# A change to a kernel

A Trainium2 kernel in raw Bass. Each change is traced through the code before it is run; then its result is given, and at the end why.

## The inputs

From the reference program:

~~~python
D_MODEL = 1024
BATCH = 1
SEQ = 256
DEPTH = 1
D_MIX = D_MODEL
HEAD_DIM = 64
G_WIDTH = D_MIX // 4
R_WIDTH = 3 * D_MIX // 8
M_WIDTH = D_MIX - G_WIDTH - R_WIDTH
G_HEADS = G_WIDTH // HEAD_DIM
R_HEADS = R_WIDTH // HEAD_DIM
M_HEADS = M_WIDTH // HEAD_DIM
CHUNK = 128
W_LORA = 64
A_LORA = 64
G_LORA = 128
CONV_K = 3
G_PROJ = 2 * G_WIDTH
R_PROJ = 3 * R_WIDTH + W_LORA + A_LORA + G_LORA
M_PROJ = 4 * M_WIDTH + 4 * M_HEADS
P_IN = G_PROJ + R_PROJ + M_PROJ
N_EXPERTS = 32
TOP_K = 4
D_FF = D_MODEL
SWIGLU_LIMIT = 7.0
SWIGLU_ALPHA = 1.702
MOE_BLOCK = 256
LN_EPS = 1e-5
RWKV_GN_EPS = 64e-5
DEEPNORM_ALPHA = (2 * DEPTH) ** 0.25
DEEPNORM_BETA = (8 * DEPTH) ** -0.25
kernel_name = 'hybrid_gmlp_rwkv7_mlstm_moe_encoder'
~~~

The reference program's inputs, by name, type and shape:

~~~text
x: float32 [1, 256, 1024]
w_in: float32 [1, 1024, 3480]
gmlp_ln_g: float32 [1, 256]
gmlp_ln_b: float32 [1, 256]
gmlp_ws: float32 [1, 4, 128, 128]
gmlp_bs: float32 [1, 4, 128]
rwkv_mu: float32 [1, 2, 1408]
rwkv_w0: float32 [1, 2, 384]
rwkv_w2: float32 [1, 2, 64, 384]
rwkv_a0: float32 [1, 2, 384]
rwkv_a2: float32 [1, 2, 64, 384]
rwkv_g2: float32 [1, 128, 384]
rwkv_k_k: float32 [1, 384]
rwkv_k_a: float32 [1, 384]
rwkv_r_k: float32 [1, 6, 64]
rwkv_ln_g: float32 [1, 384]
rwkv_ln_b: float32 [1, 384]
mlstm_conv_w: float32 [1, 3, 768]
mlstm_conv_b: float32 [1, 768]
mlstm_gate_b: float32 [1, 24]
mlstm_ln_g: float32 [1, 384]
w_out: float32 [1, 1024, 1024]
ln1_g: float32 [1, 1024]
ln1_b: float32 [1, 1024]
router_w: float32 [1, 1024, 32]
router_b: float32 [1, 32]
exp_w1: float32 [1, 32, 1024, 2048]
exp_b1: float32 [1, 32, 2048]
exp_w2: float32 [1, 32, 1024, 1024]
exp_b2: float32 [1, 32, 1024]
ln2_g: float32 [1, 1024]
ln2_b: float32 [1, 1024]
~~~

## The kernel

This version passes the check below. Parts that the changes do not touch are left out, as marked.

~~~python
import numpy as np
import concourse.bass as bass
from concourse import mybir
from contextlib import ExitStack
P = 128
D = 1024
S = 256
KD = D // P
NCH = S // P
HD = 64
RH = 6
RW = RH * HD
NP = RH // 2
GW = 256
NE = 32
TOPK = 4
SLOTS = 64
AHEAD = 8
MAXPASS = S // SLOTS
F = 1024
R0 = 512
M0 = R0 + 3 * RW + 256
PIN = M0 + 4 * RW + 24
LEVELS = (2, 4, 8, 16, 32, 64)
KAPPA = float(np.exp(-0.5))
ALPHA = 2.0 ** 0.25
LN_EPS = 1e-5
GN_EPS = 64e-5
BIG = 1e30
C_ID, C_BONE = 0, 128
C_MASK2 = 256
C_GM = C_MASK2 + 512
C_X2 = C_GM + 2 * len(LEVELS) * P
C_HSEL = C_X2 + 2 * P
C_SELM = C_HSEL + 2
C_ONES = C_SELM + RH * P
C_IOTA = C_ONES + P
NCONST = C_IOTA + P
def constants():
# ... lines 40 to 44 left out
    for d in range(2):
        before = (row < col) if d == 0 else (row > col)
        c[:, C_MASK2 + 256 * d:C_MASK2 + 256 * d + P] = before
        c[:, C_MASK2 + 256 * d + P:C_MASK2 + 256 * d + 256] = before | (row == col)
        late, early = (row, col) if d == 0 else (col, row)
        for n, m in enumerate(LEVELS):
            off = (late // (2 * m) == early // (2 * m)) & (late // m % 2 == 1) & (early // m % 2 == 0)
            o = C_GM + (d * len(LEVELS) + n) * P
            c[:, o:o + P] = off | (row == col)
        late, early = early, late
# ... lines 55 to 62 left out
ROWS = {}
# ... lines 64 to 68 left out
NROWS = _n
T_TILES = ([("C", 0, "v", 2), ("C", 128, "wa", 0), ("C", 256, "gd", 0)]
# ... lines 71 to 73 left out
MU_COL = {"r": 0, "k": 3, "v": 6, "wa": 9, "gd": 10}
NR = 11
NT = len(T_TILES)
PIECES = {"C": (R0 + 1024, 384, 2), "A": (R0, 512, 3), "B": (R0 + 512, 512, 4), "D": (M0, 512, 5),
          "E": (M0 + 512, 256, 0), "F": (M0 + 768, 384, 1), "G": (M0 + 1152, 408, 0), "H": (0, 512, 1)}
FILLS = ((0, 2, 0), (0, 3, 1), (1, 2, 0), (1, 3, 1), (0, 0, 2), (0, 1, 0), (1, 0, 2), (1, 1, 0))
OUT_ORDER = ((0, 1), (5, 6), (7, 2), (3, 4))
TOK_TILES = [(p, c) for p in "FGH" for c in range(NCH)]
def encoder_kernel(nc, t, out, dbg=None):
    f32 = mybir.dt.float32
    i32 = mybir.dt.int32
    ALU = mybir.AluOpType
    ACT = mybir.ActivationFunctionType
    X = mybir.AxisListType.X
    ctx = ExitStack()
    with ctx:
        def sem(name):
            return ctx.enter_context(nc.semaphore(name))
        SLOT = 4096
        ring = ctx.enter_context(nc.sbuf_tensor("ring", [P, 6 * SLOT], f32))
        POOLN = 28620
        pool_t = ctx.enter_context(nc.sbuf_tensor("pool", [P, POOLN], f32))
        bank = [ctx.enter_context(nc.psum_tensor(f"bank{i}", [P, 512], f32)) for i in range(8)]
        npass_i = ctx.enter_context(nc.sbuf_tensor("npass_i", [P, 1], i32))
        top = [0]
        def carve(n):
            o = top[0]
            top[0] += n
            assert top[0] <= POOLN, top[0]
            return o
        def view(o, *shape):
            n = int(np.prod(shape))
            a = pool_t[:, o:o + n]
            names = "abcd"[:len(shape)]
            if len(shape) == 1:
                return a
            return a.rearrange(f"p ({' '.join(names)}) -> p {' '.join(names)}",
                               **{k: v for k, v in zip(names[1:], shape[1:])})
        def rview(slot, o, *shape):
            n = int(np.prod(shape))
            a = ring[:, slot * SLOT + o:slot * SLOT + o + n]
            names = "abcd"[:len(shape)]
            if len(shape) == 1:
                return a
            return a.rearrange(f"p ({' '.join(names)}) -> p {' '.join(names)}",
                               **{k: v for k, v in zip(names[1:], shape[1:])})
        def pview(b, o, *shape):
            n = int(np.prod(shape))
            a = bank[b][:, o:o + n]
            names = "abcd"[:len(shape)]
            if len(shape) == 1:
                return a
            return a.rearrange(f"p ({' '.join(names)}) -> p {' '.join(names)}",
                               **{k: v for k, v in zip(names[1:], shape[1:])})
        def spread(a, n):
            return a.unsqueeze(len(a.shape)).broadcast_to(list(a.shape) + [n])
        cst = view(carve(NCONST), NCONST)
        x_tok = view(carve(2048), NCH, D)
        o_xT = carve(2048)
        xT = view(o_xT, KD, S)
        o_grp = carve(2048)
        grp = view(o_grp, NCH, D)
        pcol = view(carve(NROWS), NROWS)
        o_s = carve(1536)
# ... lines 138 to 169 left out
        pbuf = view(carve(768), 2, 384)
        sq = rview(4, 3840, NCH * 2, HD)
        gcolm = view(carve(2 * NCH * RH), 2, NCH, RH)
        emt = view(carve(NCH * RH * 2), 2, NCH, RH)
        gam = view(carve(4), 2, 2)
        own = view(carve(11), 11)
        sref = view(carve(4), 2, NCH)
        den = view(carve(4), 2, NCH)
        rec = view(carve(4), 2, NCH)
        bsum = view(carve(NCH * RH), NCH, RH)
        mix_top = top[0]
        sgq = view(o_grp, 6, S)
        kkraw = rview(4, 0, NP, S)
        kksq = rview(4, 768, NP, S)
        orw = view(o_vT, NCH, 2, HD)
        hm = view(o_vT + 256, NCH, 2, HD)
        ntmp = view(o_vT + 512, 2, NCH, HD)
        row0 = view(o_xT, 2, S)
        row1 = view(o_xT + 512, 2, S)
        row2 = view(o_xT + 1024, 2, S)
        row3 = view(o_xT + 1536, 2, S)
        prow = view(o_grp, P)
        wsraw = view(o_grp + 128, 4, P)
        nqT = rview(2, 0, 2, 4, 256)
        mpT = rview(2, 2048, 2, 4, 256)
        xm = rview(3, 0, 2, 4, P)
        oT = rview(3, 3584, NCH, P)
        xmT = rview(3, 1024, 2, 4, P)
        gm = rview(3, 2048, 2, 4, P)
        bktok = rview(3, 3072, 2, 2, P)
        srel = rview(4, 0, 2, S)
        s_exc = rview(4, 512, 2, S)
        e_inc = rview(4, 1024, 2, S)
        gsq = rview(3, 3584, NCH, GW)
        e_inv = rview(4, 1536, 2, S)
        kdir = rview(4, 2048, 2, S)
        tmpk = rview(4, 2560, 2, S)
        rrk = rview(4, 3072, S)
        kka = rview(4, 3328, S)
        kds = rview(4, 3584, S)
        ar_ = [rview(5, 1024 * b, 2, NCH, 2, P) for b in range(2)]
        ktz = [rview(5, 2048 + 512 * h, 2, NCH, P) for h in range(2)]
        btz = [rview(5, 3072 + 512 * h, 2, NCH, P) for h in range(2)]
        wout = [rview(h, 0, KD, 512) for h in range(2)]
        ln4 = view(o_s, 4, D)
        top[0] = o_m
        rw = view(carve(KD * NE), KD, NE)
        rb = view(carve(NE), NE)
        lg = view(carve(NCH * NE), NCH, NE)
        mx = view(carve(NCH * 8), NCH, 8)
        mgt = view(carve(NCH * NE), NCH, NE)
        meq = view(carve(NCH * NE), NCH, NE)
        mcum = view(carve(NCH * NE), NCH, NE)
        msk = view(carve(NCH * NE), NCH, NE)
        gates = view(carve(NCH * NE), NCH, NE)
        al_id = view(carve(P), P)
        posm = view(carve(NCH * (NE * MAXPASS + 1)), NCH, NE * MAXPASS + 1)
        gatex = view(carve(NCH * (NE * MAXPASS + 1)), NCH, NE * MAXPASS + 1)
# ... lines 228 to 243 left out
        assert top[0] <= POOLN
        w1s = [rview(q, 0, 2, 2 * F) for q in range(4)]
        w2s = [rview(4 + h, 0, 4, D) for h in range(2)]
        assert top[0] + SLOT <= POOLN
        w1x = [view(o, 2, 2 * F) for o in (top[0], o_s, o_xT)]
        ident = cst[:, C_ID:C_ID + P]
        bones = cst[:, C_BONE:C_BONE + P]
        ones = cst[:, C_ONES:C_ONES + P]
        hsel = cst[:, C_HSEL:C_HSEL + 2]
        def mask2(d):
            return cst[:, C_MASK2 + 256 * d:C_MASK2 + 256 * d + 256]
        def tri(d, inclusive):
            o = C_MASK2 + 256 * d + P * inclusive
            return cst[:, o:o + P]
        def gmask(d, n):
            o = C_GM + (d * len(LEVELS) + n) * P
            return cst[:, o:o + P]
        def par(name, i):
            return pcol[:, ROWS[name] + i:ROWS[name] + i + 1]
        LNO = {"gg": (0, GW), "gb": (GW, GW), "rg": (2 * GW, RW), "rb": (2 * GW + RW, RW),
# ... lines 264 to 267 left out
        s_small = sem("small_weights_loaded")
# ... lines 269 to 291 left out
        s_bon = sem("bonus_products_ready")
        s_prod = sem("products_done")
        s_prev = sem("products_evacuated")
        s_gps = sem("x2T_ready")
# ... lines 296 to 299 left out
        s_xn = sem("level_update_done")
        s_bk = sem("bk_transposed")
        s_bkev = sem("bk_evacuated")
        s_w = sem("w_done")
        s_wev = sem("w_evacuated")
# ... lines 305 to 361 left out
        s_one = sem("ones_ready")
        s_qk = sem("qk_ready")
        s_gtr2 = sem("tokens_transposed")
        s_htr = sem("hidden_transposed")
# ... lines 366 to 391 left out
        def row_bc(a):
            return a.unsqueeze(0).broadcast_to([P, a.shape[0]])
        block = ctx.enter_context(nc.Block())
        NPAR = 11
        @block.sync
        def _(sp):
            def load_piece(p):
                c0, n, slot = PIECES[p]
                sp.dma_start(rview(slot, 0, KD, n), w_in[:, :, c0:c0 + n]).then_inc(s_piece[p], 16)
            sp.dma_start(x_tok, x_d).then_inc(s_x, 16)
            load_piece("C")
# ... lines 403 to 417 left out
            def load_slot(e, q, odd):
                if q < 4:
                    src = ew1[e][q]
                    if q < 3 and odd:
                        sp.dma_start(w1x[q], src).then_inc(s_slotx[q], 16)
                    else:
                        sp.dma_start(w1s[q], src).then_inc(s_slot[q], 16)
                else:
                    sp.dma_start(w2s[q - 4], ew2[e][q - 4]).then_inc(s_slot[q], 16)
            def first_parts(e, it, odd):
                for q in range(3):
                    sp.wait_ge(s_w1, it * 4 + (q - 7))
                    load_slot(e, q, odd)
            def last_parts(e, it):
                sp.wait_ge(s_w1, it * 4)
                load_slot(e, 3, False)
                for q in range(4, 6):
                    sp.wait_ge(s_w2, it * 2 + (q - 5))
                    load_slot(e, q, False)
            def from_second(it0):
                with sp.Fori(0, AHEAD // 2) as e2:
                    for odd in range(2):
                        e = e2 * 2 + odd
                        first_parts(e + 2, it0 + e + 2, odd)
                        last_parts(e + 1, it0 + e + 1)
                last_parts(AHEAD + 1, it0 + (AHEAD + 1))
                with sp.Fori(AHEAD // 2, NE // 2 - 1) as e2:
                    for odd in range(2):
                        e = e2 * 2 + odd
                        first_parts(e + 2, it0 + e + 2, odd)
                        last_parts(e + 2, it0 + e + 2)
# ... lines 449 to 451 left out
            sp.wait_ge(s_grp, 7)
            for i, name in enumerate(("ln1_g", "ln1_b")):
                sp.dma_start(ln4[:, i], row_bc(t[name][0])).then_inc(s_late, 16)
            sp.dma_start(rw, t["router_w"][0].rearrange("(k p) e -> p k e", p=P)).then_inc(s_late, 16)
# ... lines 456 to 477 left out
            sp.wait_ge(s_gts, npass * NE)
            for i, name in enumerate(("ln2_g", "ln2_b")):
                sp.dma_start(ln4[:, 2 + i], row_bc(t[name][0])).then_inc(s_late2, 16)
            for c in range(NCH):
# ... lines 482 to 485 left out
        def _(act):
            A = nc.scalar.activation
# ... lines 488 to 504 left out
            for g in range(4):
                act.wait_ge(s_xtr, g + 1)
                A(xT[:, 2 * g:2 * g + 2, :], pview(g, 0, 2, S), ACT.Copy).then_inc(s_xev, 1)
            def base_of(i):
                act.wait_ge(s_proj, i + 1)
                if i >= 2:
                    act.wait_ge(s_shift, i - 1)
                piece, col, kind, j = T_TILES[i]
                if i < NR:
                    if i == 0:
                        act.wait_ge(s_pev, 2)
                    m = MU_COL[kind] + (j if kind in "rkv" else 0)
                    A(base[:, i % 2], bank[i % 4][:, 0:S], ACT.Copy, scale=own[:, m:m + 1]).then_inc(s_base, 1)
                else:
                    A(base[:, i % 2], bank[i % 4][:, 0:S], ACT.Identity, bias=par("cb", j),
                      scale=par("cw", 6 + j)).then_inc(s_base, 1)
            def z_sigmoids(pt):
                act.wait_ge(s_z, pt + 1)
                b = 4 + 2 * (pt % 2)
                for d in range(2):
                    A(sigw[:, pt, d], bank[b][:, S * d:S * d + S], ACT.Sigmoid, bias=par("w0", 3 * d + pt))
                    last = A(icl[:, pt, d], bank[b + 1][:, S * d:S * d + S], ACT.Sigmoid,
                             bias=par("a0", 3 * d + pt))
                last.then_inc(s_sig, 1)
            for i in range(NR):
                base_of(i)
                if i == 3:
                    act.wait_ge(s_shift, 2)
                    A(wa[0:64], wa[0:64], ACT.Tanh).then_inc(s_lora, 1)
                if i == 4:
                    act.wait_ge(s_shift, 3)
                    A(gd, gd, ACT.Sigmoid).then_inc(s_lora, 1)
            z_sigmoids(0)
            z_sigmoids(1)
            base_of(11)
            base_of(12)
            z_sigmoids(2)
            base_of(13)
            base_of(14)
            act.wait_ge(s_kmx, 2)
            A(kk, kk, ACT.Sqrt).then_inc(s_kkd, 1)
            act.wait_ge(s_vtr, 1)
            A(vtok[:, 0], bank[4][:, 0:RW], ACT.Copy)
            A(vtok[:, 1], bank[5][:, 0:RW], ACT.Copy).then_inc(s_vev, 1)
            base_of(15)
            base_of(16)
            act.wait_ge(s_vtr, 2)
            A(gate_r[:, 0], bank[6][:, 0:RW], ACT.Copy)
            A(gate_r[:, 1], bank[7][:, 0:RW], ACT.Copy).then_inc(s_vev, 1)
            act.wait_ge(s_shift, NT)
            A(sgq, qk, ACT.Sigmoid).then_inc(s_silu, 1)
            for j in range(4):
# ... lines 557 to 559 left out
                if piece == "F":
                    A(mv[:, c, :, 0:HD], b[:, 0:RW].rearrange("p (h e) -> p h e", h=RH), ACT.Copy).then_inc(s_base, 1)
                else:
                    A(osig[:, c], b[:, 0:RW], ACT.Sigmoid)
                    A(gt[:, c], b[:, RW:RW + 24], ACT.Copy).then_inc(s_base, 1)
            def inv_root(which):
                roots[0] += 1
                act.wait_ge(s_var, roots[0])
                v = stat[which][1]
                A(v, v, ACT.Ln).then_inc(s_ach, 1)
                achain[0] += 1
                act.wait_ge(s_ach, achain[0])
                A(v, v, ACT.Exp, scale=-0.5).then_inc(s_std, 1)
            def key_scales(pt):
                if pt:
                    act.wait_ge(s_bon, pt)
                A(rrk, rT[:, pt], ACT.Copy, scale=par("rk", pt))
                A(kka, kT[:, pt], ACT.Copy, scale=par("ka", pt)).then_inc(s_ksc, 1)
            def decay_exps(pt):
                act.wait_ge(s_rel, pt + 1)
                A(e_inv, srel, ACT.Exp, scale=KAPPA)
                A(e_inc, srel, ACT.Exp, scale=-KAPPA)
                A(gam[:, pt % 2], gam[:, pt % 2], ACT.Exp, scale=-KAPPA)
                A(s_exc, s_exc, ACT.Exp, scale=-KAPPA).then_inc(s_exp, 1)
            act.wait_ge(s_kk2, 1)
            key_scales(0)
            decay_exps(0)
            for j in (4, 5):
                act.wait_ge(s_proj, NT + j + 1)
                A(gel[:, j - 4], bank[(NT + j) % 4][:, 0:512], ACT.Gelu).then_inc(s_base, 1)
            act.wait_ge(s_grow, 1)
            A(row1[0:6], row1[0:6], ACT.Exp, scale=-1.0).then_inc(s_ach, 1)
            act.wait_ge(s_ach, 1)
            A(row1[0:6], row1[0:6], ACT.Ln, bias=1.0).then_inc(s_gact, 1)
            def factors(h):
                act.wait_ge(s_arg, h + 1)
                A(ebuf, ebuf, ACT.Exp, scale=-1.0).then_inc(s_de, 1)
            for pt in range(NP):
                for d in range(2):
                    act.wait_ge(s_bk, 2 * pt + d + 1)
                    for h in range(2):
                        hc = slice(HD * h, HD * h + HD)
                        last = A(bktok[:, d, :, hc], pview(4 * d + 2, 0, 2, 2, P)[:, :, h, hc], ACT.Copy)
                    last.then_inc(s_bkev, 1)
                for d in range(2):
                    act.wait_ge(s_x2, 2 * pt + d + 1)
                    A(xm[:, d], pview(1 + 4 * d, 0, 4, P), ACT.Copy).then_inc(s_xup, 1)
                for n in range(len(LEVELS)):
                    for d in range(2):
                        act.wait_ge(s_xn, 12 * pt + 2 * n + d + 1)
                        if n < len(LEVELS) - 1:
                            A(xm[:, d], pview(1 + 4 * d, 0, 4, P), ACT.Copy)
                        A(xmT[:, d], pview(2 + 4 * d, 0, 4, P), ACT.Copy).then_inc(s_xup, 1)
                    if n == 0 and pt:
                        inv_root("r")
                    if n == 1:
                        if pt == 0:
                            act.wait_ge(s_gcol, 1)
                            A(emt, emt, ACT.Exp, scale=-1.0).then_inc(s_gcev, 1)
# ... lines 619 to 627 left out
                for step in range(2):
                    for d in range(2):
                        c = d if step == 0 else 1 - d
                        act.wait_ge(s_w, 4 * pt + 2 * step + d + 1)
                        A(wbuf[:, d, c::2], pview(4 * d + 1, 0, 2, HD), ACT.Copy).then_inc(s_wev, 1)
                    for d in range(2):
                        c = d if step == 0 else 1 - d
                        act.wait_ge(s_u, 4 * pt + 2 * step + d + 1)
                        A(ubuf[:, d, c::2], pview(4 * d + 2, 256, 4, HD)[:, c::2], ACT.Copy).then_inc(s_uev, 1)
                    if step == 0:
                        for d in range(2):
                            act.wait_ge(s_h, 2 * pt + d + 1)
                            for h in range(2):
                                hp = slice(HD * h, HD * h + HD)
                                last = A(hst[hp, d, hp], bank[4 * d][hp, 0:HD], ACT.Copy, scale=gam[hp, pt % 2, d:d + 1])
                            last.then_inc(s_hev, 1)
                        if pt == NP - 1:
                            inv_root("m")
                act.wait_ge(s_o, pt + 1)
                A(oT, pview(3, 0, NCH, P), ACT.Copy).then_inc(s_oTe, 1)
            for g in range(3):
                act.wait_ge(s_gT, g + 1)
                A(xT[:, 2 * g:2 * g + 2, :], pview(g, 0, 2, S), ACT.Copy).then_inc(s_gTe, 1)
            inv_root("r")
            act.wait_ge(s_gT, 4)
            A(xT[:, 6:8, :], pview(3, 0, 2, S), ACT.Copy).then_inc(s_gTe, 1)
            def wide_root(n):
                act.wait_ge(s_var2, n)
                v = mvar[:, (n - 1) % 2, 1:2]
                achain[0] += 1
                A(v, v, ACT.Ln).then_inc(s_ach, 1)
                act.wait_ge(s_ach, achain[0])
                A(v, v, ACT.Exp, scale=-0.5).then_inc(s_std2, 1)
            for c in range(NCH):
                wide_root(c + 1)
                for q in range(2):
                    act.wait_ge(s_x1t, 2 * c + q + 1)
                    A(xT[:, 4 * q:4 * q + 4, P * c:P * c + P], pview(2 * c + q, 0, 4, P), ACT.Copy).then_inc(s_x1e, 1)
            act.wait_ge(s_rexp_in, 1)
            for c in range(NCH):
                last = A(gates[:, c], lg[:, c], ACT.Exp, bias=small[:, c:c + 1])
            last.then_inc(s_rexp, 1)
            act.wait_ge(s_gath, 1)
            A(xsr, bank[7][:, :], ACT.Copy).then_inc(s_xsr, 1)
            act.wait_ge(s_gtr2, 1)
            A(xs, pview(7, 0, 4, P), ACT.Copy).then_inc(s_xs, 1)
            act.wait_ge(s_moe, 2)
            npass = act.value_load(npass_i[0:1, 0:1], min_val=1, max_val=MAXPASS)
            with act.Fori(0, npass) as p:
                with act.Fori(0, NE) as e:
                    it = p * NE + e
                    act.wait_ge(s_gts, it + 1)
                    A(gT, bank[6][:, 0:S], ACT.Copy).then_inc(s_gtev, 1)
                    act.wait_ge(s_hg, it + 1)
                    A(sg, hr, ACT.Sigmoid, scale=1.702).then_inc(s_hs, 1)
                    act.wait_ge(s_gath, it + 2)
                    A(xsr, bank[7][:, :], ACT.Copy).then_inc(s_xsr, 1)
                    act.wait_ge(s_htr, it + 1)
                    A(hT, pview(4, 0, 4, P), ACT.Copy).then_inc(s_htev, 1)
                    act.wait_ge(s_gtr2, it + 2)
                    A(xs, pview(7, 0, 4, P), ACT.Copy).then_inc(s_xs, 1)
                    act.wait_ge(s_w2, it * 2 + 2)
                    A(ysb, bank[6][:, :], ACT.Copy).then_inc(s_yev, 1)
            wide_root(3)
            wide_root(4)
        @block.tensor
        def _(pe):
            mm = nc.tensor.matmul
            tr = nc.tensor.transpose
            pe.wait_ge(s_cst, 16)
            pe.wait_ge(s_x, 16)
            for g in range(4):
                for k in range(2):
                    for c in range(NCH):
                        last = tr(pview(g, 0, 2, S)[:, k, P * c:P * c + P],
                                  x_tok[:, c, P * (2 * g + k):P * (2 * g + k + 1)], ident)
                last.then_inc(s_xtr, 1)
            pe.wait_ge(s_par, 16 * NPAR)
            tr(bank[4][:, 0:NROWS], prow[0:NROWS, :], ident[0:NROWS, 0:NROWS])
            for g in range(4):
                last = tr(bank[5][:, P * g:P * g + P], wsraw[:, g], ident)
            last.then_inc(s_ptr, 1)
            pe.wait_ge(s_xev, 4)
            loaded = []
            def piece_ready(p):
                if p not in loaded:
                    pe.wait_ge(s_piece[p], 16)
                    loaded.append(p)
            def bank_free(i):
                if i >= 4:
                    if i - 4 < NT:
                        pe.wait_ge(s_shift, i - 3)
                    else:
                        pe.wait_ge(s_base, i - 3)
            def t_tile(i):
                p, col, _, _ = T_TILES[i]
                piece_ready(p)
                bank_free(i)
                w = rview(PIECES[p][2], 0, KD, PIECES[p][1])
                for k in range(KD):
                    last = mm(bank[i % 4][:, 0:S], w[:, k, col:col + P], xT[:, k], start=(k == 0), stop=(k == KD - 1))
                last.then_inc(s_proj, 1)
            def tok_tile(j):
                p, c = TOK_TILES[j]
                piece_ready(p)
                bank_free(NT + j)
                n = PIECES[p][1]
                w = rview(PIECES[p][2], 0, KD, n)
                for k in range(KD):
                    last = mm(bank[(NT + j) % 4][:, 0:n], xT[:, k, P * c:P * c + P], w[:, k, :],
                              start=(k == 0), stop=(k == KD - 1))
                last.then_inc(s_proj, 1)
            def z_tiles(pt):
                b = 4 + 2 * (pt % 2)
                if pt == 2:
                    pe.wait_ge(s_sig, 1)
                for d in range(2):
                    mm(bank[b][:, S * d:S * d + S], lora2[0:64, d, P * pt:P * pt + P], wa[0:64], start=True, stop=True)
                for d in range(2):
                    last = mm(bank[b + 1][:, S * d:S * d + S], lora2[64:128, d, P * pt:P * pt + P], wa[64:128],
                              start=True, stop=True)
                last.then_inc(s_z, 1)
# ... lines 750 to 763 left out
            mm(bank[7][:, 0:S], bones, kf[:, 512:768], start=True, stop=True).then_inc(s_ss, 1)
            t_tile(13)
            t_tile(14)
            pe.wait_ge(s_sig, 3)
            for c in range(NCH):
                for pt in range(NP):
                    last = tr(bank[4 + c][:, P * pt:P * pt + P], vT[:, pt, P * c:P * c + P], ident)
            last.then_inc(s_vtr, 1)
            t_tile(15)
            t_tile(16)
            pe.wait_ge(s_kmx, 2)
            pe.wait_ge(s_lora, 2)
            for c in range(NCH):
                last = mm(bank[6 + c][:, 0:RW], gd[:, P * c:P * c + P], g2, start=True, stop=True)
            last.then_inc(s_vtr, 1)
            for j in range(6):
                tok_tile(j)
            pe.wait_ge(s_base, NT + 4)
            pe.wait_ge(s_vev, 1)
            for k in range(4):
                for c in range(NCH):
                    last = tr(bank[4 + k // 2][0:RH, S * (k % 2) + P * c:S * (k % 2) + P * c + P],
                              gt[:, c, RH * k:RH * k + RH], ident)
            last.then_inc(s_gtr, 1)
            def m_rows(h):
                if h:
                    pe.wait_ge(s_pt, h)
                for d in range(2):
                    last = mm(bank[3][:, S * d:S * d + S], cst[0:RH, C_SELM + P * h:C_SELM + P * h + P],
                              row1[0:RH, d], start=True, stop=True)
                last.then_inc(s_mb, 1)
            def scores(h):
                pe.wait_ge(s_arg, h + 1)
                hp = slice(HD * (h % 2), HD * (h % 2) + HD)
                for sc in range(NCH):
                    last = mm(bank[3][:, S * sc:S * sc + S], qk[hp, 3 + h // 2, P * sc:P * sc + P], qk[hp, h // 2],
                              start=True, stop=True)
                last.then_inc(s_sc, 1)
            def weigh(h):
                pe.wait_ge(s_pt, h + 1)
                pe.wait_ge(s_bev, h // 2 + 1)
                if h:
                    pe.wait_ge(s_hn, h)
                nd = pview(7, 0, 2, NCH, 65)
                for d, c, parts in ((0, 0, ((0, 0),)), (0, 1, ((0, P), (1, S))),
                                    (1, 0, ((0, 0), (1, P))), (1, 1, ((1, S),))):
                    for n, (sc, col) in enumerate(parts):
                        last = mm(nd[:, d, c], pbuf[:, d, col:col + P], mv[:, sc, h], start=(n == 0),
                                  stop=(n == len(parts) - 1))
                last.then_inc(s_pv, 1)
            def gate_cols():
                pe.wait_ge(s_grow, 2)
                for kind, r in ((0, row3), (1, row0)):
                    for d in range(2):
                        for c in range(NCH):
                            i = 12 * (2 * kind + d) + RH * c
                            tr(bank[7][:, i:i + RH], r[0:RH, d, P * c:P * c + P], ident[0:RH, 0:RH])
            def scans_turned(pt):
                pe.wait_ge(s_oTe, pt + 1)
                pe.wait_ge(s_hn, 2 * pt + 2)
                for c in range(NCH):
                    last = tr(bank[7][:, P * c:P * c + P], oT[:, c], ident)
                last.then_inc(s_ot, 1)
            def bonus_sums(pt):
                if pt:
                    pe.wait_ge(s_oev, pt)
                pe.wait_ge(s_bon, pt + 1)
                for c in range(NCH):
                    last = mm(bank[7][:, 64 + 2 * c:66 + 2 * c], bon[:, pt, P * c:P * c + P], hsel, start=True, stop=True)
                last.then_inc(s_bs, 1)
            pe.wait_ge(s_base, NT + 6)
            pe.wait_ge(s_vev, 2)
            pe.wait_ge(s_grow, 1)
            pe.wait_ge(s_qk, 1)
            pe.wait_ge(s_one, 1)
            pe.wait_ge(s_msk_c, 16)
            for pt in range(NP):
                ar = ar_[pt % 2]
                pe.wait_ge(s_ops, pt + 1)
                for n, (d, f, b) in enumerate(FILLS):
                    h = f % 2
                    if f == 1:
                        pe.wait_ge(s_prev, 8 * pt + 1 + 2 * d)
                    for c in range(NCH):
                        last = mm(pview(4 * d + b, 0, 2, 256)[:, c], (ktz, btz)[f // 2][h][:, d, c],
                                  ar[:, d, c].rearrange("p a t -> p (a t)"), start=True, stop=True)
                    last.then_inc(s_prod, 1)
                    if n == 3 and pt:
                        scans_turned(pt - 1)
                for d in range(2):
                    pe.wait_ge(s_prev, 8 * pt + 5 + 2 * d)
                    for h in range(2):
                        tr(pview(4 * d + 2, 0, 2, 2, P)[:, 0, h], btz[h][:, d, d], ident)
                        last = tr(pview(4 * d + 2, 0, 2, 2, P)[:, 1, h], ktz[h][:, d, d], ident)
                    last.then_inc(s_bk, 1)
                for d in range(2):
                    pe.wait_ge(s_gps, 2 * pt + d + 1)
                    for j in range(4):
                        last = tr(pview(1 + 4 * d, 0, 4, P)[:, j], xmT[:, d, j], ident)
                    last.then_inc(s_x2, 1)
                for n in range(len(LEVELS)):
                    for d in range(2):
                        pe.wait_ge(s_xup, 14 * pt + 2 * n + d + 1)
                        if n == 0:
                            pe.wait_ge(s_prev, 8 * pt + 6 + 2 * d)
                        for j in range(4):
                            last = mm(pview(4 * d, 0, 4, P)[:, j], mpT[:, d, j, 0:P], xm[:, d, j], start=True, stop=True)
                        last.then_inc(s_a, 1)
                    if n == 1:
                        if pt == 0:
# ... lines 874 to 876 left out
                    for d in range(2):
                        pe.wait_ge(s_g, 12 * pt + 2 * n + d + 1)
                        if n == 0:
                            pe.wait_ge(s_bkev, 2 * pt + d + 1)
                        for j in range(4):
                            if n < len(LEVELS) - 1:
                                mm(pview(1 + 4 * d, 0, 4, P)[:, j], xmT[:, d, j], gm[:, d, j], start=True, stop=True)
                            last = mm(pview(2 + 4 * d, 0, 4, P)[:, j], gm[:, d, j], xmT[:, d, j], start=True, stop=True)
# ... lines 885 to 892 left out
                    if n == 4:
                        weigh(2 * pt + 1)
                    if n == 5 and pt == NP - 1:
                        pe.wait_ge(s_gv, 1)
                        for g in range(4):
# ... lines 898 to 900 left out
                def v_of(c, h):
                    return vtok[:, c, HD * (2 * pt + h):HD * (2 * pt + h) + HD]
                for step in range(2):
                    for d in range(2):
# ... lines 905 to 908 left out
                        if step == 1:
                            mm(w[:, 0:P], ar[:, d, c, 0], hst[:, d], start=True, stop=False)
                        for h in range(2):
                            last = mm(w[:, HD * h:HD * h + HD], nqT[:, d, 2 * h + c, 0:P], v_of(c, h), start=(step == 0),
# ... lines 913 to 923 left out
                    if step == 0:
                        for d in range(2):
                            pe.wait_ge(s_uev, 4 * pt + d + 1)
                            for h in range(2):
                                hp = slice(HD * h, HD * h + HD)
                                mm(bank[4 * d][hp, 0:HD], bktok[:, d, 0, hp], ubuf[:, d, 2 * h + d], start=True, stop=False)
                                last = mm(bank[4 * d][hp, 0:HD], bktok[:, d, 1, hp], v_of(d, h), start=False, stop=True)
                            last.then_inc(s_h, 1)
                pe.wait_ge(s_uev, 4 * pt + 4)
                if pt == NP - 1:
                    pe.wait_ge(s_grp, 5)
                for c in range(NCH):
                    for d in range(2):
# ... lines 937 to 940 left out
                        for h in range(2):
                            j = 2 * h + c
                            mm(bank[3][HD * h:HD * h + HD, P * c:P * c + P], v_of(c, h), nqT[:, d, j, P:2 * P],
                               start=False, stop=False)
                    last = mm(bank[3][:, P * c:P * c + P], hst[:, 1 - c], ar[:, 1 - c, c, 1], start=False, stop=True)
                last.then_inc(s_o, 1)
            pe.wait_ge(s_wout, 32)
            for g, (ka, kb) in enumerate(OUT_ORDER):
                pe.wait_ge(s_grp, 7 if g == 3 else 6)
                for n, k in enumerate((ka, kb)):
                    for c in range(NCH):
                        last = tr(pview(g, 0, 2, S)[:, n, P * c:P * c + P], grp[:, c, P * k:P * k + P], ident)
                last.then_inc(s_gT, 1)
                if g == 2:
# ... lines 955 to 971 left out
            for c in range(NCH):
                pe.wait_ge(s_x1, c + 1)
                for q in range(2):
                    for k in range(4):
                        last = tr(pview(2 * c + q, 0, 4, P)[:, k], x_tok[:, c, P * (4 * q + k):P * (4 * q + k + 1)], ident)
                    last.then_inc(s_x1t, 1)
                for k in range(KD):
# ... lines 979 to 993 left out
            def gather_rows():
                for c in range(NCH):
                    for hf in range(2):
                        last = mm(bank[7][SLOTS * hf:SLOTS * hf + SLOTS, :], sel[:, c], x_tok[:, c, 512 * hf:512 * hf + 512],
                                  start=(c == 0), stop=(c == NCH - 1))
                last.then_inc(s_gath, 1)
            def gather_turn(n):
                pe.wait_ge(s_xsr, n)
                for j in range(4):
                    o = 256 * (j // 2) + j % 2
                    last = tr(pview(7, 0, 4, P)[:, j], xsr[:, o:o + 255:2], ident)
                last.then_inc(s_gtr2, 1)
            def combine(c, stop):
                for hf in range(2):
                    hp = slice(SLOTS * hf, SLOTS * hf + SLOTS)
                    last = mm(bank[2 * c + hf][:, :], gT[hp, P * c:P * c + P], ysb[hp, :], start=False, stop=stop,
                              skip_group_check=True)
                return last
            def bias_rows(n):
                for g in range(n):
                    gp = slice(NE * g, NE * g + NE)
                    for hf in range(2):
                        last = mm(bank[4 + g][SLOTS * hf:SLOTS * hf + SLOTS, :], esel[gp],
                                  bias[gp, 512 * hf:512 * hf + 512], start=True, stop=False)
                return last
# ... lines 1019 to 1083 left out
        def _(pool):
# ... lines 1085 to 1091 left out
            def mask_factors(h):
                pool.wait_ge(s_de, h + 1)
                for d in range(2):
                    diag = ebuf[:, d].rearrange("p (b t) -> p b t", b=3)[:, 0::2]
                    last = nc.gpsimd.tensor_tensor(diag, diag, tri(d, 1).unsqueeze(1).broadcast_to([P, 2, P]), ALU.mult)
                last.then_inc(s_dm, 1)
            for pt in range(NP):
                for d in range(2):
                    pool.wait_ge(s_prev, 8 * pt + 2 + 2 * d)
                    m = mpT[:, d, :, 0:P]
                    nc.gpsimd.tensor_tensor(m, m, ident.unsqueeze(1).broadcast_to([P, 4, P]), ALU.add).then_inc(s_pch, 1)
                    pool.wait_ge(s_pch, 2 * pt + d + 1)
                    x2 = cst[:, C_X2 + P * d:C_X2 + P * d + P]
# ... lines 1105 to 1111 left out
        def _(dve):
            steps = [0]
            norms = [0]
            V = nc.vector
            def link(ins):
                steps[0] += 1
                ins.then_inc(s_dch, 1)
                dve.wait_ge(s_dch, steps[0])
            def norm_a(which, a, tmp, w, eps):
                g = a.shape[1]
                mean, var = stat[which][0][:, 0:g], stat[which][1][:, 0:g]
                link(V.tensor_reduce(mean, a, X, ALU.add))
                link(V.tensor_scalar(mean, mean, 1.0 / w, None, ALU.mult))
                link(V.tensor_tensor(a, a, spread(mean, w), ALU.subtract))
                link(V.tensor_tensor(tmp, a, a, ALU.mult))
                link(V.tensor_reduce(var, tmp, X, ALU.add))
                V.tensor_scalar(var, var, 1.0 / w, eps, ALU.mult, ALU.add).then_inc(s_var, 1)
            def norm_b(which, a, w):
                norms[0] += 1
                dve.wait_ge(s_std, norms[0])
                g = a.shape[1]
                link(V.tensor_tensor(a, a, spread(stat[which][1][:, 0:g], w), ALU.mult))
            def flat(a):
                return a.rearrange("p c h e -> p (c h) e")
            def rows(key, pt):
                o = LNO[key][0] + P * pt
                return wide(lnb[:, o:o + P], 2)
            def wide(a, n):
                return a.unsqueeze(1).broadcast_to([P, n] + list(a.shape[1:]))
# ... lines 1141 to 1181 left out
            def prep_scan(pt):
                dve.wait_ge(s_sig, pt + 1)
                for d in range(2):
                    for c in range(NCH):
                        o = srel[:, d, P * c:P * c + P]
                        i = sigw[:, pt, d, P * c:P * c + P]
                        if d:
                            o, i = o[:, ::-1], i[:, ::-1]
                        last = V.tensor_tensor_scan(o, ones, i, 0.0, ALU.mult, ALU.add)
                link(last)
            def prep_relative(pt):
                s4 = srel.rearrange("p d (c t) -> p d c t", c=NCH)
                V.tensor_scalar(sref[:, 0], s4[:, 0, :, P - 1], 0.5, None, ALU.mult)
                link(V.tensor_scalar(sref[:, 1], s4[:, 1, :, 0], 0.5, None, ALU.mult))
                V.tensor_tensor(gam[:, pt % 2], sref[:, :, 0], sref[:, :, 1], ALU.add)
                sf = srel.rearrange("p d (c t) -> p (d c) t", c=NCH)
                link(V.tensor_tensor(sf, sf, spread(sref.rearrange("p d c -> p (d c)"), P), ALU.subtract))
                V.tensor_tensor(s_exc, srel, sigw[:, pt], ALU.subtract).then_inc(s_rel, 1)
            def prep_keys(pt):
                dve.wait_ge(s_ksc, pt + 1)
                link(V.scalar_tensor_tensor(tmpk, icl[:, pt], -1.0, wide(kka, 2), ALU.add, ALU.mult))
                link(V.tensor_tensor(kdir, tmpk, wide(kT[:, pt], 2), ALU.add))
                link(V.tensor_tensor(kds, kdir[:, 0], kdir[:, 1], ALU.add))
                V.tensor_tensor(bon[:, pt], rrk, kds, ALU.mult).then_inc(s_bon, 1)
                link(V.tensor_tensor(tmpk, icl[:, pt], wide(kk[:, pt], 2), ALU.mult))
            def prep_operands(pt):
                ar = ar_[pt % 2]
                dve.wait_ge(s_exp, pt + 1)
                if pt:
                    dve.wait_ge(s_bk, 2 * pt)
                def by_chunk(a):
                    return a.rearrange("p d (c t) -> p d c t", c=NCH)
                for h in range(2):
                    own_half = hsel[:, h:h + 1]
                    V.scalar_tensor_tensor(ktz[h], by_chunk(kdir), own_half, by_chunk(e_inv), ALU.mult, ALU.mult)
                    V.scalar_tensor_tensor(btz[h], by_chunk(tmpk), own_half, by_chunk(e_inv), ALU.mult, ALU.mult)
                for d in range(2):
                    V.scalar_tensor_tensor(ar[:, d, :, 0], by_chunk(s_exc)[:, d], -1.0,
                                           kk[:, pt].rearrange("p (c t) -> p c t", c=NCH), ALU.mult, ALU.mult)
                    last = V.tensor_tensor(ar[:, d, :, 1], by_chunk(e_inc)[:, d],
                                           rT[:, pt].rearrange("p (c t) -> p c t", c=NCH), ALU.mult)
                last.then_inc(s_ops, 1)
            dve.wait_ge(s_msk_c, 16)
            prep_scan(0)
            prep_relative(0)
            prep_keys(0)
            dve.wait_ge(s_silu, 1)
            V.tensor_tensor(qk[:, 0:3], qk[:, 0:3], sgq[:, 0:3], ALU.mult)
            V.scalar_tensor_tensor(qk[:, 3:6], sgq[:, 3:6], HD ** -0.5, qk[:, 3:6], ALU.mult, ALU.mult).then_inc(s_qk, 1)
            prep_operands(0)
            dve.wait_ge(s_gtr, 1)
            dve.wait_ge(s_small, 64)
            r0, r1, r2, r3 = row0[0:RH], row1[0:RH], row2[0:RH], row3[0:RH]
            for d in range(2):
                V.tensor_scalar(r3[:, d], bank[4][0:RH, S * d:S * d + S], gbias[0:RH, d:d + 1], None, ALU.add)
                last = V.tensor_scalar(r0[:, d], bank[5][0:RH, S * d:S * d + S], gbias[0:RH, 2 + d:3 + d], None, ALU.add)
            link(last)
            V.scalar_tensor_tensor(r1, r0, -1.0, r0, ALU.mult, ALU.max).then_inc(s_grow, 1)
            def gate_rows():
                dve.wait_ge(s_gact, 1)
                link(V.scalar_tensor_tensor(r0, r0, 0.0, r1, ALU.min, ALU.subtract))
                for d in range(2):
                    a, b = r0[:, d], r2[:, d]
                    if d:
                        a, b = a[:, ::-1], b[:, ::-1]
                    on = ones[0:RH, 0:1].broadcast_to([RH, S])
                    last = V.tensor_tensor_scan(b, on, a, 0.0, ALU.mult, ALU.add)
# ... lines 1249 to 1258 left out
            def gmlp_out():
                dve.wait_ge(s_gmix, 1)
                for g in range(4):
                    last = V.scalar_tensor_tensor(grp[:, :, HD * g:HD * g + HD], pview(3, P * g, NCH, HD), par("bs", g),
                                                  gel[:, :, HD * g:HD * g + HD], ALU.add, ALU.mult)
                last.then_inc(s_grp, 1)
            def args(h):
                dve.wait_ge(s_mb, h + 1)
                if h:
                    dve.wait_ge(s_pt, h)
                for d, col, sc, t0, n in ((0, 0, 0, 0, S), (0, S, 1, P, P), (1, 0, 0, 0, P), (1, P, 1, 0, S)):
                    last = V.tensor_scalar(ebuf[:, d, col:col + n], bank[3][:, S * d + t0:S * d + t0 + n],
                                           gcolm[:, d, sc, h:h + 1], 0.0, ALU.subtract, ALU.max)
                last.then_inc(s_arg, 1)
            def weights(h):
                dve.wait_ge(s_sc, h + 1)
                dve.wait_ge(s_dm, h + 1)
                if h:
                    dve.wait_ge(s_pv, h)
                for d, col, src, n in ((0, 0, 0, S), (0, S, S + P, P), (1, 0, 0, P), (1, P, S, S)):
                    last = V.tensor_tensor(pbuf[:, d, col:col + n], ebuf[:, d, col:col + n], bank[3][:, src:src + n], ALU.mult)
                last.then_inc(s_pt, 1)
# ... lines 1281 to 1294 left out
            def scans_out(pt):
                dve.wait_ge(s_ot, pt + 1)
                V.tensor_copy(orw, pview(7, 0, NCH, 2, HD)).then_inc(s_oev, 1)
                dve.wait_ge(s_oev, pt + 1)
            def mlstm_norm_b(pt):
                norm_b("m", flat(hm), HD)
                h2 = hm.rearrange("p c h e -> p c (h e)")
                link(V.tensor_tensor(h2, h2, rows("mg", pt), ALU.mult))
                V.tensor_tensor(grp[:, :, GW + RW + P * pt:GW + RW + P * pt + P], h2, osig[:, :, P * pt:P * pt + P],
                                ALU.mult).then_inc(s_grp, 1)
            def rwkv_norm_b(pt):
                norm_b("r", flat(orw), HD)
                o2 = orw.rearrange("p c h e -> p c (h e)")
                link(V.tensor_tensor(o2, o2, rows("rg", pt), ALU.mult))
                link(V.tensor_tensor(o2, o2, rows("rb", pt), ALU.add))
                link(V.tensor_tensor(sq, vtok[:, :, P * pt:P * pt + P].rearrange("p c (h e) -> p c h e", h=2),
                                     spread(bsum[:, :, 2 * pt:2 * pt + 2], HD), ALU.mult))
                link(V.tensor_tensor(o2, o2, sq.rearrange("p (c h) e -> p c (h e)", c=NCH), ALU.add))
                V.tensor_tensor(grp[:, :, GW + P * pt:GW + P * pt + P], o2, gate_r[:, :, P * pt:P * pt + P],
                                ALU.mult).then_inc(s_grp, 1)
            dve.wait_ge(s_lnb, 80)
            for pt in range(NP):
                for n, (d, f, b) in enumerate(FILLS):
                    dve.wait_ge(s_prod, 8 * pt + n + 1)
                    h = f % 2
                    V.tensor_tensor((nqT, mpT)[f // 2][:, d, 2 * h:2 * h + 2], pview(4 * d + b, 0, 2, 256),
                                    wide(mask2(d), 2), ALU.mult).then_inc(s_prev, 1)
                for n in range(len(LEVELS)):
                    for d in range(2):
                        dve.wait_ge(s_a, 12 * pt + 2 * n + d + 1)
# ... lines 1325 to 1398 left out
            iota = cst[:, C_IOTA:C_IOTA + P]
            V.tensor_scalar(al_id, ident, ALPHA, None, ALU.mult).then_inc(s_al, 1)
            link(V.memset(hot[0:3 * NE], 0.0))
            for i in range(MAXPASS):
# ... lines 1403 to 1481 left out
_INS = ["x", "w_in", "gmlp_ln_g", "gmlp_ln_b", "gmlp_ws", "gmlp_bs", "rwkv_mu", "rwkv_w0", "rwkv_w2", "rwkv_a0",
# ... lines 1483 to 1485 left out
DEBUG = False
def kernel(**inputs):
# ... lines 1488 to 1492 left out
    for name in _INS:
        a = np.ascontiguousarray(inputs[name])
        arrays[f"in_{name}"] = a
        t[name] = nc.dram_tensor(f"in_{name}", a.shape, mybir.dt.from_np(a.dtype), kind="ExternalInput").ap()
    arrays["in_consts"] = constants()
    t["consts"] = nc.dram_tensor("in_consts", (P, NCONST), f32, kind="ExternalInput").ap()
    out = nc.dram_tensor("out", (1, S, D), f32, kind="ExternalOutput").ap()
    dbg = {"grp": nc.dram_tensor("dbg_grp", (S, D), f32, kind="ExternalOutput").ap()} if DEBUG else None
# ... lines 1501 to 1504 left out
~~~

## The check

Each version is built for the chip and then run in the instruction-level simulator with its race detector on. The run must end, and the outputs must be finite and agree with the reference within bounds. A version can fail by a data race, a semaphore race, a deadlock, NaN or inf, wrong values, a read of memory that it has not written, or a refusal by the build. The simulator fills memory that was never written with NaN and refuses most reads of bytes that still belong to an earlier tile.

## Change 1, to the kernel above

~~~diff
--- before.py
+++ after.py
@@ -184,10 +184,10 @@
         orw = view(o_vT, NCH, 2, HD)
         hm = view(o_vT + 256, NCH, 2, HD)
         ntmp = view(o_vT + 512, 2, NCH, HD)
-        row0 = view(o_xT, 2, S)
-        row1 = view(o_xT + 512, 2, S)
-        row2 = view(o_xT + 1024, 2, S)
-        row3 = view(o_xT + 1536, 2, S)
+        row0 = view(o_grp, 2, S)
+        row1 = rview(5, 3072, 2, S)
+        row2 = view(o_grp + 512, 2, S)
+        row3 = view(o_grp + 1024, 2, S)
         prow = view(o_grp, P)
         wsraw = view(o_grp + 128, 4, P)
         nqT = rview(2, 0, 2, 4, 256)
@@ -208,8 +208,8 @@
         kka = rview(4, 3328, S)
         kds = rview(4, 3584, S)
         ar_ = [rview(5, 1024 * b, 2, NCH, 2, P) for b in range(2)]
-        ktz = [rview(5, 2048 + 512 * h, 2, NCH, P) for h in range(2)]
-        btz = [rview(5, 3072 + 512 * h, 2, NCH, P) for h in range(2)]
+        kt = rview(5, 2048, 2, NCH, P)
+        bt = rview(5, 2560, 2, NCH, P)
         wout = [rview(h, 0, KD, 512) for h in range(2)]
         ln4 = view(o_s, 4, D)
         top[0] = o_m
@@ -526,6 +526,7 @@
                     last = A(icl[:, pt, d], bank[b + 1][:, S * d:S * d + S], ACT.Sigmoid,
                              bias=par("a0", 3 * d + pt))
                 last.then_inc(s_sig, 1)
+            nc.scalar.preload_act_table_set("sigmoid_and_others")
             for i in range(NR):
                 base_of(i)
                 if i == 3:
@@ -581,12 +582,14 @@
                 A(e_inc, srel, ACT.Exp, scale=-KAPPA)
                 A(gam[:, pt % 2], gam[:, pt % 2], ACT.Exp, scale=-KAPPA)
                 A(s_exc, s_exc, ACT.Exp, scale=-KAPPA).then_inc(s_exp, 1)
+            nc.scalar.preload_act_table_set("natural_log_exp_and_others")
             act.wait_ge(s_kk2, 1)
             key_scales(0)
             decay_exps(0)
             for j in (4, 5):
                 act.wait_ge(s_proj, NT + j + 1)
                 A(gel[:, j - 4], bank[(NT + j) % 4][:, 0:512], ACT.Gelu).then_inc(s_base, 1)
+            nc.scalar.preload_act_table_set("natural_log_exp_and_others")
             act.wait_ge(s_grow, 1)
             A(row1[0:6], row1[0:6], ACT.Exp, scale=-1.0).then_inc(s_ach, 1)
             act.wait_ge(s_ach, 1)
@@ -597,10 +600,7 @@
             for pt in range(NP):
                 for d in range(2):
                     act.wait_ge(s_bk, 2 * pt + d + 1)
-                    for h in range(2):
-                        hc = slice(HD * h, HD * h + HD)
-                        last = A(bktok[:, d, :, hc], pview(4 * d + 2, 0, 2, 2, P)[:, :, h, hc], ACT.Copy)
-                    last.then_inc(s_bkev, 1)
+                    A(bktok[:, d], pview(4 * d + 2, 0, 2, P), ACT.Copy).then_inc(s_bkev, 1)
                 for d in range(2):
                     act.wait_ge(s_x2, 2 * pt + d + 1)
                     A(xm[:, d], pview(1 + 4 * d, 0, 4, P), ACT.Copy).then_inc(s_xup, 1)
@@ -667,6 +667,7 @@
             for c in range(NCH):
                 last = A(gates[:, c], lg[:, c], ACT.Exp, bias=small[:, c:c + 1])
             last.then_inc(s_rexp, 1)
+            nc.scalar.preload_act_table_set("sigmoid_and_others")
             act.wait_ge(s_gath, 1)
             A(xsr, bank[7][:, :], ACT.Copy).then_inc(s_xsr, 1)
             act.wait_ge(s_gtr2, 1)
@@ -688,6 +689,7 @@
                     A(xs, pview(7, 0, 4, P), ACT.Copy).then_inc(s_xs, 1)
                     act.wait_ge(s_w2, it * 2 + 2)
                     A(ysb, bank[6][:, :], ACT.Copy).then_inc(s_yev, 1)
+            nc.scalar.preload_act_table_set("natural_log_exp_and_others")
             wide_root(3)
             wide_root(4)
         @block.tensor
@@ -776,7 +778,7 @@
             for c in range(NCH):
                 last = mm(bank[6 + c][:, 0:RW], gd[:, P * c:P * c + P], g2, start=True, stop=True)
             last.then_inc(s_vtr, 1)
-            for j in range(6):
+            for j in range(5):
                 tok_tile(j)
             pe.wait_ge(s_base, NT + 4)
             pe.wait_ge(s_vev, 1)
@@ -785,6 +787,7 @@
                     last = tr(bank[4 + k // 2][0:RH, S * (k % 2) + P * c:S * (k % 2) + P * c + P],
                               gt[:, c, RH * k:RH * k + RH], ident)
             last.then_inc(s_gtr, 1)
+            tok_tile(5)
             def m_rows(h):
                 if h:
                     pe.wait_ge(s_pt, h)
@@ -840,22 +843,23 @@
             for pt in range(NP):
                 ar = ar_[pt % 2]
                 pe.wait_ge(s_ops, pt + 1)
-                for n, (d, f, b) in enumerate(FILLS):
-                    h = f % 2
-                    if f == 1:
+                for n in range(0, len(FILLS), 2):
+                    d, f, _ = FILLS[n]
+                    if f == 0:
                         pe.wait_ge(s_prev, 8 * pt + 1 + 2 * d)
                     for c in range(NCH):
-                        last = mm(pview(4 * d + b, 0, 2, 256)[:, c], (ktz, btz)[f // 2][h][:, d, c],
-                                  ar[:, d, c].rearrange("p a t -> p (a t)"), start=True, stop=True)
-                    last.then_inc(s_prod, 1)
-                    if n == 3 and pt:
+                        for h in range(2):
+                            hp = slice(HD * h, HD * h + HD)
+                            last = mm(pview(4 * d + FILLS[n + h][2], 0, 2, 256)[:, c], (kt, bt)[f // 2][hp, d, c],
+                                      ar[hp, d, c].rearrange("p a t -> p (a t)"), start=True, stop=True)
+                            if c == 1:
+                                last.then_inc(s_prod, 1)
+                    if n == 2 and pt:
                         scans_turned(pt - 1)
                 for d in range(2):
                     pe.wait_ge(s_prev, 8 * pt + 5 + 2 * d)
-                    for h in range(2):
-                        tr(pview(4 * d + 2, 0, 2, 2, P)[:, 0, h], btz[h][:, d, d], ident)
-                        last = tr(pview(4 * d + 2, 0, 2, 2, P)[:, 1, h], ktz[h][:, d, d], ident)
-                    last.then_inc(s_bk, 1)
+                    tr(pview(4 * d + 2, 0, 2, P)[:, 0], bt[:, d, d], ident)
+                    tr(pview(4 * d + 2, 0, 2, P)[:, 1], kt[:, d, d], ident).then_inc(s_bk, 1)
                 for d in range(2):
                     pe.wait_ge(s_gps, 2 * pt + d + 1)
                     for j in range(4):
@@ -1211,10 +1215,8 @@
                     dve.wait_ge(s_bk, 2 * pt)
                 def by_chunk(a):
                     return a.rearrange("p d (c t) -> p d c t", c=NCH)
-                for h in range(2):
-                    own_half = hsel[:, h:h + 1]
-                    V.scalar_tensor_tensor(ktz[h], by_chunk(kdir), own_half, by_chunk(e_inv), ALU.mult, ALU.mult)
-                    V.scalar_tensor_tensor(btz[h], by_chunk(tmpk), own_half, by_chunk(e_inv), ALU.mult, ALU.mult)
+                V.tensor_tensor(kt, by_chunk(kdir), by_chunk(e_inv), ALU.mult)
+                V.tensor_tensor(bt, by_chunk(tmpk), by_chunk(e_inv), ALU.mult)
                 for d in range(2):
                     V.scalar_tensor_tensor(ar[:, d, :, 0], by_chunk(s_exc)[:, d], -1.0,
                                            kk[:, pt].rearrange("p (c t) -> p c t", c=NCH), ALU.mult, ALU.mult)
@@ -1230,6 +1232,7 @@
             V.scalar_tensor_tensor(qk[:, 3:6], sgq[:, 3:6], HD ** -0.5, qk[:, 3:6], ALU.mult, ALU.mult).then_inc(s_qk, 1)
             prep_operands(0)
             dve.wait_ge(s_gtr, 1)
+            dve.wait_ge(s_qk, 1)
             dve.wait_ge(s_small, 64)
             r0, r1, r2, r3 = row0[0:RH], row1[0:RH], row2[0:RH], row3[0:RH]
             for d in range(2):
~~~

### Trace

1. The hunks in order:
- `row0`, `row2`, `row3` move to `o_grp` +0, +512, +1024. `row1` moves to ring slot 5, 3072..3583.
- `ktz`/`btz` become `kt` (slot 5, 2048..2559) and `bt` (2560..3071).
- Five `preload_act_table_set` calls are added on the Scalar queue.
- The `bktok` evacuation becomes one copy of 256 columns of bank 4d+2.
- `tok_tile(5)` moves behind the `s_gtr` increment.
- The fills go in pairs, each head on its own 64 partitions. The transposes go from four to two per direction.
- `prep_operands` drops the `hsel` factor.
- `dve.wait_ge(s_qk, 1)` is added.

2. Rows against `sgq`. `sgq` is `view(o_grp, 6, S)`, columns 0..1535, exactly the span of rows 0, 2 and 3. Can a row write overtake a read of `sgq`? Its readers are the two Vector products; the second carries `.then_inc(s_qk, 1)`. The first row write comes after `dve.wait_ge(s_qk, 1)`. The Vector queue is strict FIFO, and the second product's completion covers the first by the convention of `last.then_inc`. The Scalar write of `sgq` is behind `s_silu`. Columns 0..767 (first product) and 768..1535 (second) are both finished. The new wait closes this.

3. Rows against `grp`. `grp` is [2, 1024], so chunk 1 starts at +1024.
- `gmlp_out` writes 0..255 and 1024..1279, over `row0` and `row3`.
- `rwkv_norm_b(0)` writes 256..383 and 1280..1407, over the same two.
- `mlstm_norm_b(0)` writes 640..767, over `row2`, and 1664..1791, over nothing.

Are the rows dead by then? The printed Tensor reader of `row3` and `row0` is `gate_cols`, whose results feed `gcolm`, read by `args(0)`. The m-head norms need head results, hence `args`, hence `gcolm`. `gmlp_out` needs `s_gmix`, and the matching Tensor work sits at `n == 5 and pt == NP - 1`. `rwkv_norm_b(0)` needs the turned scans of pt 0, which come in pt 1. `row2` is written by a scan in `gate_rows` on Vector. The end of `gate_rows` is left out, so its remaining reads are not visible. Only `row1` has long printed life, in `m_rows(h)`, and it was not placed in `grp`.

4. `row1` in slot 5. Slot 5 holds piece D (8*512 = 4096 columns), `ar_` 0..2047, `kt`, `bt` up to 3071, then `row1` up to 3583. No overlap remains. D must be read out first: its tiles are feature tiles, all done by `act.wait_ge(s_shift, NT)`, and Vector has waited on `s_silu` behind it. At the other end, `w2s[1]` is loaded into slot 5. Its first load is left out, but that load already had to come after the last read of `ar`, in the matmuls before `s_o`. `m_rows` for the last head feeds `weigh(2 * pt + 1)` at n == 4, earlier in Tensor order. `row1` is written by Vector before Scalar's Exp, guarded by `s_grow`.

5. `tok_tile(5)`. It uses index 22, bank 2, and `bank_free` asks `s_base >= 19`; the preceding wait for NT + 4 = 21 covers that. `s_proj` still reaches 23, and Scalar waits NT + 5 + 1 = 23 before the second Gelu. Does the gate transpose lose an order? It needs `gt`, written at `s_base` 21, and banks 4 and 5, unrelated to bank 2. Vector, released by `s_gtr`, formerly wrote rows over `xT`; while tile 5 reads `xT` that would race, but no row lies in `o_xT` now. The ring reuse of piece H's slot 1 by `wout` depends on a left-out wait, so it cannot be read here. Bank 2 is next written by a fill after `pe.wait_ge(s_base, NT + 6)`.

Could this move close a cycle? Gelu waits behind `decay_exps(0)`, which needs `s_rel` from Vector; Vector gives it before it waits on `s_gtr`. Scalar's next wait, `s_grow`, needs `s_gtr`, which Tensor now gives before `tok_tile(5)`. No cycle.

6. Fills, by hand for pt = 0.
- n=0: d=0, f=2, `bt`. c=0: h0 to bank 0, h1 to bank 1. c=1: h0 bank 0 with increment 1, h1 bank 1 with increment 2.
- n=2: banks 4 and 5, increments 3 and 4.
- n=4: f=0, wait `s_prev >= 1`, banks 2 and 0, `kt`, increments 5 and 6.
- n=6: wait `s_prev >= 3`, banks 6 and 4, increments 7 and 8.

Vector waits `8 * pt + n + 1` and reads `FILLS[n]`, the same order. For pt = 2 the values are 17..24, with waits 17 and 19. Bank 0's second use waits for evacuation 1, bank 4's for evacuation 3. Completion order is sound: the Trainium skill's tensor engine page says matmuls start and end in program order.

7. Row tiles. Partitions 0..63 and 64..127 are different row tiles, and the PSUM page warns against two row tiles writing one bank at once. Within a pair the banks differ: 0/1, 4/5, 2/0, 6/4. Bank 0 is reused by h1 only after Vector emptied it. Both c writes of a bank use one row tile. Every matmul has `start=True, stop=True`, so the cleared bits over a bank harm nothing. The operands `kt[hp, d, c]` [64, 128] and `ar[hp, d, c]` [64, 256] share start partition 0 or 64, as in `scores`. The output is 256 of 512 columns.

8. Values. Formerly the masked key had zeros in the other half, so the 128-row contraction equalled the 64-row one now used. The transposes formerly gave two half-zero blocks per operand, of which Scalar took only columns `hc` of head h. A transpose of unmasked `bt[:, d, d]` has head 0 in columns 0..63 and head 1 in 64..127, the same `bktok`. Index 0 is `bt`, index 1 is `kt`, matching the old order. The state matmuls read `bktok[:, d, 0, hp]` and `[:, d, 1, hp]`, fully written.

9. Bank 2 + 4d: transposes wait `s_prev >= 8*pt + 5 + 2*d`, the evacuation of n=4 or n=6. They write columns 0..255 and Scalar reads precisely those. The level matmul into the bank waits on `s_bkev`, whose count is still one per direction.

10. `kt`/`bt` reuse. `prep_operands(pt)` waits `s_bk >= 2*pt`, the previous pass's last transposes, which follow all its fills. `kdir` and `tmpk` are linked, and `e_inv` is behind `s_exp`. The inputs [P, 2, 2, 128] have equal shapes. The last `ar` write carries `s_ops` and follows both products in the FIFO.

11. `scans_turned(pt - 1)` ran after n = 3 and now runs after the pair n = 2, 3: the same place.

12. Table preloads. `sigmoid_and_others` and `natural_log_exp_and_others` are set names the skill lists. Sqrt and Gelu belong to other sets; the skill says the compiler back end puts a load before each activation that needs one. A preload touches no tensor and no semaphore. The call's own rules are not visible.

13. Forecast. No printed line gives a fault. The riskiest new access is the `row0`/`row3` write over `sgq`, closed by `dve.wait_ge(s_qk, 1)`. What remains open is the left-out load wait for slot 1, the tail of `gate_rows`, and the preload call. The version is expected to pass.

Verdict before the run: it passes the check (chance of passing: 84 in 100).

### Result

The version passed the check. It also gave the right result on a Trainium2 chip.

## Why change 1 passed

A near version failed with a data race:

~~~text
RaceCondition: Single-core race (core 0)
WRITE(pool) without proper synchronization with prior op READ(pool) which is DVE instruction #80, but this WRITE is only synchronized with DVE instructions through #78.
Prior Instruction I-2856 : DVE TensorScalarPtr out=[dt.float32@pool_set+21321:[[28620, 128], [1, 768]]] in=[dt.float32@pool_set+8450:[[28620, 128], [1, 768]], 0.125, dt.float32@pool_set+21321:[[28620, 128], [1, 768]]] op0=AluOpType.mult reverse0=False op1=AluOpType.mult reverse1=False apply_transpose=False is_tensor_scalar_addr=False is_scalar_tensor_tensor=True is_tensor_tensor_scan=False negate_second_output=False  update:S[qk_ready]++1
[cut]
~~~

From that version to this one:

~~~diff
--- before.py
+++ after.py
@@ -1233,4 +1233,5 @@
             prep_operands(0)
             dve.wait_ge(s_gtr, 1)
+            dve.wait_ge(s_qk, 1)
             dve.wait_ge(s_small, 64)
             r0, r1, r2, r3 = row0[0:RH], row1[0:RH], row2[0:RH], row3[0:RH]
~~~

The new rows lie on live data. `sgq = view(o_grp, 6, S)` fills `o_grp` columns 0..1535, the span of `row0`, `row2` and `row3`. The last reader of `sgq` is the product on `qk[:, 3:6]`, which ends in `.then_inc(s_qk, 1)`. Between it and the row writes, `prep_operands(0)` links nothing, and `s_gtr` comes from Tensor transposes that do not depend on that product.

The near version lacks `dve.wait_ge(s_qk, 1)`, and its message names that read: I-2856, with scalar 0.125 (`HD ** -0.5`) and `update:S[qk_ready]++1`. The carves printed put `o_grp` at 3586 + 2048 + 2048 = 7682, so input 8450 is `o_grp` + 768, the start of `sgq[:, 3:6]`. The read is Vector #80, while the write is synchronized only through #78, the last `link` in `prep_keys(0)`. The cut message does not name the write; likely it is the first one to `r3`, at `o_grp` + 1024.

The deciding rule comes from the message: a Vector write over bytes that an earlier Vector instruction reads needs a wait that covers that read's completion, or an explicit drain between them, and queue order does not count. The added wait supplies it. The earlier kernel kept these rows in `o_xT`, off `sgq`. Whether the near version would harm a chip run is not run.

The trace in hindsight. The forecast was right. Step 2 decided it: it found the overlap of 0..1535 and closed it with the added wait, the one line by which the near version differs. The recount agrees: `tok_tile(5)` uses index 22 and bank 2, `s_proj` reaches 23, the pt = 2 fills count 17..24 with waits 17 and 19, and there are five preloads. Steps 3, 4, 5 and 12 rested in part on left-out lines or the unseen preload call: the tail of `gate_rows`, the first `w2s[1]` load, the slot 1 reload by `wout`. The pass settles these for the simulator, and the correct chip run supports the preloads and the row-tiled fills there.

To carry over. When scratch rows move onto a buffer that the same Vector queue has just read, find the last read and require, before the first write, a wait that covers that read's completion, such as one on a semaphore that it or a later Vector compute instruction increments, or an explicit drain. Queue order and a wait on another engine's unrelated work do not satisfy the race detector.
